# A change to a kernel

A Trainium2 kernel in raw Bass. Each change is traced through the code before it is run; then its result is given, and at the end why.

## The inputs

From the reference program:

~~~python
D_MODEL = 1024
BATCH = 1
SEQ = 256
DEPTH = 2
DEC_BATCH = 8
DEC_SEQ = 8
PAST_LEN = 2048
PAGE_SIZE = 128
D_MIX = D_MODEL
D_SSD = D_MIX // 2
SSD_HEAD_DIM = 64
N_SSD_HEADS = D_SSD // SSD_HEAD_DIM
N_SSD_GROUPS = 2
SSD_HEADS_PER_GROUP = N_SSD_HEADS // N_SSD_GROUPS
D_STATE = 128
CONV_W = 4
CONV_DIM = D_SSD + 2 * N_SSD_GROUPS * D_STATE
D_ATTN = D_MIX - D_SSD
HEAD_DIM = 64
N_Q_HEADS = D_ATTN // HEAD_DIM
N_KV_HEADS = 2
Q_PER_KV = N_Q_HEADS // N_KV_HEADS
KV_DIM = N_KV_HEADS * HEAD_DIM
WINDOW = 128
BLOCK = 128
ROPE_THETA = 10000.0
N_META = 16
META_PAD = (-N_META) % BLOCK
IN_DIM = D_SSD + CONV_DIM + N_SSD_HEADS + D_ATTN + 2 * KV_DIM
D_FF = 2816
N_EXPERTS = 8
TOP_K = 2
MOE_BLOCK = 128
N_DENSE = (DEPTH + 1) // 2
N_MOE = DEPTH // 2
EPS = 1e-6
NEG = -1e30
ATTN_SCALE = HEAD_DIM ** -0.5
kernel_name = 'hymba_ssd_swa_sink_moe_step'
~~~

The reference program's inputs, by name, type and shape:

~~~text
x_prompt: float32 [1, 256, 1024]
x_sample: float32 [8, 8, 1024]
state_ssm: float32 [2, 8, 8, 64, 128]
state_conv: float32 [2, 8, 3, 1024]
cache_meta_k: float32 [2, 8, 16, 2, 64]
cache_meta_v: float32 [2, 8, 16, 2, 64]
cache_win_k: float32 [2, 8, 128, 2, 64]
cache_win_v: float32 [2, 8, 128, 2, 64]
meta_tokens: float32 [16, 1024]
norm_mix_w: float32 [2, 1024]
w_in: float32 [2, 1024, 2312]
conv_w: float32 [2, 4, 1024]
conv_b: float32 [2, 1024]
dt_bias: float32 [2, 8]
a_log: float32 [2, 8]
d_skip: float32 [2, 8]
ssd_norm_w: float32 [2, 512]
q_norm_w: float32 [2, 64]
k_norm_w: float32 [2, 64]
sinks: float32 [2, 8]
attn_norm_w: float32 [2, 512]
w_out: float32 [2, 1024, 1024]
norm_ffn_w: float32 [2, 1024]
w_gate: float32 [1, 1024, 2816]
w_up: float32 [1, 1024, 2816]
w_down: float32 [1, 2816, 1024]
w_router: float32 [1, 1024, 8]
moe_w_gate: float32 [1, 8, 1024, 2816]
moe_w_up: float32 [1, 8, 1024, 2816]
moe_w_down: float32 [1, 8, 2816, 1024]
~~~

## The kernel

This version passes the check below. Parts that the changes do not touch are left out, as marked.

~~~python
from contextlib import ExitStack
import numpy as np
import concourse.bass as bass
from concourse import mybir
F32 = mybir.dt.float32
U32 = mybir.dt.uint32
I32 = mybir.dt.int32
ALU = mybir.AluOpType
ACT = mybir.ActivationFunctionType
AX = mybir.AxisListType
D = 1024
DK = D // 128
LAYERS = 2
META, SEQ = 16, 256
NP = META + SEQ
SB, ST = 8, 8
NT = NP + SB * ST
TILES = ((0, 128), (128, 128), (256, NT - 256))
# ... lines 19 to 21 left out
NCONV = NPAD - 3
S0 = NP + 3
WIN = 128
# ... lines 25 to 33 stand in the diff
RING, SLAB = 11, 2048
GU_SLABS = FC
DOWN_SLABS = FC // 2
FFN_SLABS = GU_SLABS + DOWN_SLABS
IN_SLABS, OUT_SLABS = 10, 4
FOLDED = (0, 6, 3, 6)
# ... lines 40 to 51 left out
def constants():
# ... lines 53 to 57 left out
    def rows(a):
        return np.pad(a, ((0, 128 - a.shape[0]), (0, 0)))
    parts = {"ident": np.eye(128, dtype=np.float32)}
# ... lines 61 to 84 left out
    last = np.concatenate([(j <= i) & (i - j < WIN), np.ones((128, META), bool)], 1)
    parts["mask_c"] = mask(last | (r % 32 >= NP - 256))
    tq, bq = r % ST, r // 32
    w, m, n = np.arange(WIN)[None, :], np.arange(4 * META)[None, :], np.arange(NT - 256)[None, :] - (NP - 256)
    new = [(n >= 0) & (n // ST == bq + 4 * half) & (n % ST <= tq) for half in range(2)]
    parts["mask_s"] = mask(np.concatenate([new[0], np.broadcast_to(w > tq, (128, WIN)), m // META == bq, new[1]], 1))
# ... lines 91 to 96 stand in the diff
        n += a.shape[1]
    return np.ascontiguousarray(np.concatenate(list(parts.values()), 1), dtype=np.float32), at
CONST, CONST_AT = constants()
def bc(ap, axis, n):
    a = ap.unsqueeze(axis)
    shape = list(a.shape)
    shape[axis] = n
    return a.to_broadcast(shape)
GROUP = 4
# ... lines 106 to 111 left out
def weight_loads(a, l):
# ... lines 113 to 116 left out
    rows = w.rearrange("(k p) n -> p k n", p=128)
# ... lines 118 to 120 left out
    for part in range(2):
# ... lines 122 to 147 left out
def hymba_step(nc, a, o):
# ... lines 149 to 158 left out
    with scope:
        def sb(name, cols, dt=F32, rows=128):
            return scope.enter_context(nc.sbuf_tensor(name, [rows, cols], dt))
        def sem(name):
            return scope.enter_context(nc.semaphore(name))
        bank = [scope.enter_context(nc.psum_tensor(f"bank{i}", [128, 512], F32)) for i in range(8)]
# ... lines 165 to 168 left out
        params = sb("params", 128)
        small = sb("small", 512)
        arena_cols = 20736
        arena = sb("arena", arena_cols)
        index8 = sb("index8", 24, U32)
        row_of = sb("row_of", 6, I32)
        more_of = sb("more_of", 6, I32)
# ... lines 176 to 182 stand in the diff
            at, n = CONST_AT[name]
            return const[:, at:at + n]
        ident, halves, turn, cosT, sinT, iota = (C(x) for x in ("ident", "halves", "turn", "cos", "sin", "iota"))
        upper, lower = C("upper"), C("lower")
# ... lines 187 to 260 left out
        squares = [arena[:, at9:at9 + DK * NT].rearrange("p (k t) -> p k t", k=DK) for at9 in (9 * NT + DK * RAWC + DK * NPAD, 9 * NT + DK * RAWC)]
        squares = [squares[0], squares[1], squares[0], squares[0]]
        hidT = arena[:, 0:FC * NT].rearrange("p (f t) -> p f t", f=FC)
        gate_s = [arena[:, FC * NT + i * NT:FC * NT + (i + 1) * NT] for i in range(2)]
# ... lines 265 to 273 stand in the diff
        last_pick = arena[:, 11300:11300 + 3 * SLOTS].rearrange("p (i s) -> p i s", i=3)
        last_rows = arena[0:SLOTS, 8608:8608 + NT]
# ... lines 276 to 284 stand in the diff
            return route[:, i:i + n].rearrange("p (i e) -> p i e", e=w)
        sm = [0]
# ... lines 287 to 310 left out
        ones = sb("ones", 128)
# ... lines 312 to 346 left out
        gu_psum, silu_ready, hid_ready, down_psum = sem("gu_psum"), sem("silu_ready"), sem("hid_ready"), sem("down_psum")
        logit_psum, chosen, gates_exp, count_psum, placed = (sem(x) for x in ("logit_psum", "chosen", "gates_exp", "count_psum", "placed"))
        router_ready, raw_psum, raw_kept, xtok_act = (sem(x) for x in ("router_ready", "raw_psum", "raw_kept", "xtok_act"))
        xg_psum, xg_ready = sem("xg_psum"), sem("xg_ready")
        rows_blank, rows_scattered, xrows_here = (sem(x) for x in ("rows_blank", "rows_scattered", "xrows_here"))
        yT_psum, yT_ready, y_psum, ytok_ready, ytok_free, y_stored = (sem(x) for x in ("yT_psum", "yT_ready", "y_psum", "ytok_ready", "ytok_free", "y_stored"))
        y_here = [sem(f"y_here{i}") for i in range(3)]
        xtok_psum, summed, tokens_stored = (sem(x) for x in ("xtok_psum", "summed", "tokens_stored"))
        last_picked, last_psum, last_ready, last_added = (sem(x) for x in ("last_picked", "last_psum", "last_ready", "last_added"))
# ... lines 356 to 365 left out
        def _(sp):
            xp, xs, mt = a["x_prompt"][0], a["x_sample"].rearrange("b t d -> (b t) d"), a["meta_tokens"]
            sp.dma_start(xtok_in[0:META, 0, :], mt).then_inc(tokens_here, 16)
            sp.dma_start(xtok_in[META:128, 0, :], xp[0:112, :]).then_inc(tokens_here, 16)
            sp.dma_start(xtok_in[:, 1, :], xp[112:240, :]).then_inc(tokens_here, 16)
            sp.dma_start(xtok_in[0:16, 2, :], xp[240:256, :]).then_inc(tokens_here, 16)
            sp.dma_start(xtok_in[16:80, 2, :], xs).then_inc(tokens_here, 16)
            for n, loads in enumerate(fixed):
                if n == 4:
                    sp.dma_start(const[:, 128:], a["const"][:, 128:]).then_inc(const_here, 16)
                if n >= RING:
# ... lines 377 to 390 stand in the diff
                        which, k0, nk, c0, cols = gu_slab(j)
                        w = (a["moe_w_gate"], a["moe_w_up"])[which]
                        dst = slots[s].rearrange("p (k n) -> p k n", k=nk)
                        src = w[0, e, 128 * k0:128 * (k0 + nk), c0:c0 + cols].rearrange("(k p) n -> p k n", p=128)
                    else:
                        r0 = 256 * (j - GU_SLABS)
# ... lines 397 to 407 stand in the diff
                sp.dma_start(yp[0:112, :], x_tok[META:128, 0, :]).then_inc(tokens_stored, 16)
                sp.wait_ge(summed, done + 2)
                sp.dma_start(yp[112:240, :], x_tok[:, 1, :]).then_inc(tokens_stored, 16)
                sp.wait_ge(summed, done + 3)
                sp.dma_start(yp[240:256, :], x_tok[0:16, 2, :]).then_inc(tokens_stored, 16)
# ... lines 413 to 423 stand in the diff
        def _(pool):
            pool.memset(ones[:, :], 1.0).then_inc(set_up, 1)
# ... lines 426 to 428 left out
            with nc.allow_non_contiguous_dma(reason="small tables"):
                def fold_squares(n):
                    sq = squares[n]
                    for k in range(1, FOLDED[n] + 1):
# ... lines 433 to 435 left out
                        nc.gpsimd.tensor_tensor(sq[:, 0, :], sq[:, 0, :], sq[:, k, :], ALU.add).then_inc(squares_added, 1)
# ... lines 437 to 459 left out
                for l in range(LAYERS):
                    if l:
                        pool.wait_ge(hid_ready, 1)
# ... lines 463 to 487 left out
                    for name, t in (("k", ktok), ("v", vtok)):
                        def rows(ap):
                            return ap.rearrange("w g d -> w (g d)")
                        pool.dma_start(rows(o[f"p_meta_{name}"][l, 0]), t[0:META, 0, :]).then_inc(outputs_stored, 16)
                        pool.dma_start(rows(o[f"p_win_{name}"][l, 0, 0:112]), t[16:128, 1, :]).then_inc(outputs_stored, 16)
                        pool.dma_start(rows(o[f"p_win_{name}"][l, 0, 112:128]), t[0:16, 2, :]).then_inc(outputs_stored, 16)
                        for b in range(SB):
                            pool.dma_start(rows(o[f"s_win_{name}"][l, b, WIN - ST:WIN]), t[16 + 8 * b:24 + 8 * b, 2, :]).then_inc(outputs_stored, 16)
                    def load_states(pr):
                        pool.dma_start(h0[pr], a["state_ssm"][l, :, 2 * pr:2 * pr + 2].rearrange("b h p n -> (h p) b n")).then_inc(h0_here[pr], 16)
                    def batch_blocks(g):
                        nc.gpsimd.tensor_tensor(Bexp[0:80, :, :], bc(Btok[0:80, 2, 128 * g:128 * g + 128], 1, SB), bc(C("batch")[0:80, :], 2, 128), ALU.mult).then_inc(Bexp_ready, 1)
# ... lines 500 to 509 left out
                    if l:
# ... lines 511 to 515 left out
                        nc.gpsimd.tensor_tensor(router[:, :, 0:EXPERTS], wdt, bc(params[:, r0:r0 + DK], 2, EXPERTS), ALU.mult).then_inc(router_ready, 1)
                    pool.wait_ge(tok_ready, 5 * l + 2)
                    batch_blocks(0)
                    for pr in range(4):
# ... lines 520 to 524 left out
                            batch_blocks(1)
                        pool.wait_ge(sstate_ready, 2 * (n + 1))
# ... lines 527 to 533 stand in the diff
                        if i or c:
# ... lines 535 to 543 stand in the diff
                    for i, (t0, n) in enumerate(TILES):
                        for c in range(2):
                            if paced:
                                pool.wait_ge(gu_psum, 2 * FC + 2 * GROUPS * (EXPERTS - 1) + 7 + 2 * i + c)
# ... lines 548 to 563 stand in the diff
            pool.wait_ge(outputs_stored, 16 * LAYERS * (2 + 2 * (3 + SB)))
            pool.wait_ge(kv_stored, 32 * LAYERS)
# ... lines 566 to 568 left out
        def _(pe):
# ... lines 570 to 576 left out
            def half_rows(i, half):
                t0, n = TILES[i]
                where = bank[((2, 5, 4), (6, 1, 2))[half][i]]
# ... lines 580 to 582 left out
            def norm_sums(n):
                first = FOLDED[n]
# ... lines 585 to 603 left out
            for l in range(LAYERS):
# ... lines 605 to 867 left out
                def token_rows(out, chunks, i):
                    t0, n = TILES[i]
# ... lines 870 to 1052 left out
                if l == 0:
# ... lines 1054 to 1071 left out
                    for half in range(2):
                        for f in range(FC):
# ... lines 1074 to 1077 left out
                            pe.wait_ge(hid_ready, f + 1)
                            for i in range(4):
                                if half and f == 0:
                                    pe.wait_ge(xT_ready, 16 + i + 1)
                                if blk == 0 and i == 3:
                                    pe.wait_ge(hid_ready, FC - 1)
# ... lines 1084 to 1091 left out
            pe.wait_ge(chosen, 1)
            m = R(0)
            for j in range(3):
                nj = TILES[j][1]
                for i in range(j, 3):
                    n = TILES[i][1]
                    after = lower[0:n, LOFF[1] + 128:LOFF[1] + 128 + nj] if i == j else ones[0:n, 0:nj]
                    ins = mm(bank[7][0:nj, 32 + 8 * j:40 + 8 * j], after, m[0:n, i, :], start=(i == j), stop=(i == 2))
            ins.then_inc(count_psum, 1)
            pe.wait_ge(rstd_ready, 4)
            for i, (t0, n) in enumerate(TILES):
# ... lines 1103 to 1108 stand in the diff
            pe.wait_ge(placed, 1)
            for c in range(DK):
# ... lines 1111 to 1132 stand in the diff
                        pe.wait_ge(hid_ready, k * GROUPS + (FC + g - 1))
                    elif g == 1 and not first:
                        pe.wait_ge(ytok_ready, 2 * k)
                    for w in range(2):
                        into = bank[((3, 4), (2, 7))[g % 2][w]]
                        held = [4 * g + 2 * w, 4 * g + 2 * w + 1] if nf == GROUP else [WIDE + w]
                        for j in held:
                            which, k0, nk, c0, cols = gu_slab(j)
                            s = (MOE0 + j) % RING
                            pe.wait_ge(slab_here[s], k * (16 * FFN_SLABS // RING) + (fixed_seen[s] + 16 * (j // RING + 1)))
                            weights = slots[s].rearrange("p (k n) -> p k n", k=nk)
# ... lines 1144 to 1151 stand in the diff
                            owed[0] += 1
                        ins.then_inc(gu_psum, 1)
# ... lines 1154 to 1160 stand in the diff
                    s = (MOE0 + j) % RING
                    if f % 2 == 0:
                        pe.wait_ge(slab_here[s], k * (16 * FFN_SLABS // RING) + (fixed_seen[s] + 16 * (j // RING + 1)))
                    if f % GROUP == 0:
                        pe.wait_ge(hid_ready, k * GROUPS + (FC + f // GROUP + 1))
# ... lines 1166 to 1173 stand in the diff
                        elif c < DK - 1:
                            pay(ins)
# ... lines 1176 to 1206 stand in the diff
            def link(ins):
                step[0] += 1
                ins.then_inc(act_step, 1)
                act.wait_ge(act_step, step[0])
# ... lines 1211 to 1215 left out
            with nc.allow_non_contiguous_dma(reason="small tables"):
                act.dma_start(ident, a["const"][:, 0:128]).then_inc(ident_here, 16)
                prow = conv_[:, 128:256]
                for l in range(LAYERS):
                    r = PARAM_ROWS * l
                    def row(r0, n, src):
# ... lines 1222 to 1230 left out
            def half_rows(i, half):
                act.wait_ge(xtok_psum, 3 * half + i + 1)
                n = TILES[i][1]
                f(x_tok[0:n, i, 512 * half:512 * half + 512], bank[((2, 5, 4), (6, 1, 2))[half][i]][0:n, :], ACT.Copy).then_inc(xtok_act, 1)
            def norm(n, out):
# ... lines 1236 to 1242 left out
                f(out, out, ACT.Exp, scale=-0.5).then_inc(rstd_ready, 1)
            for l in range(LAYERS):
# ... lines 1245 to 1376 left out
                def decays(pr):
                    if pr >= 2:
                        act.wait_ge(ypair_psum, 4 * l + pr - 1)
                    for hh in range(2):
                        h = 2 * pr + hh
                        R, E = decay_rows[:, NT * hh:NT * hh + NT], decay[h % 4]
# ... lines 1383 to 1391 left out
                def states_turned(pr):
# ... lines 1393 to 1395 left out
                    f(h0T[pr % 2][:, 0:4, :], bank[2][:, :].rearrange("p (b n) -> p b n", b=4), ACT.Copy).then_inc(h0T_act, 1)
                def group_norm(g):
# ... lines 1398 to 1403 left out
                    f(rstd_m, rstd_m, ACT.Exp, scale=-0.5).then_inc(mixrstd_ready, 1)
# ... lines 1405 to 1411 left out
                f(rstd_m[:, 0:80], rstd_m[:, 0:80], ACT.Exp, scale=-0.5).then_inc(mixrstd_ready, 1)
# ... lines 1413 to 1425 left out
                if l == 0:
                    silu_table()
                    for c in range(FC):
                        act.wait_ge(gu_psum, 2 * c + 1)
                        if c >= 2:
                            act.wait_ge(hid_ready, c - 1)
                        f(gate_s[c % 2], bank[1 + c % 2][:, 0:NT], ACT.Silu).then_inc(silu_ready, 1)
            for i, half in ((1, 0), (2, 0), (0, 1), (1, 1), (2, 1)):
# ... lines 1434 to 1470 stand in the diff
            step = [0]
            def link(ins):
                step[0] += 1
                ins.then_inc(dve_step, 1)
                dve.wait_ge(dve_step, step[0])
# ... lines 1476 to 1487 left out
            for l in range(LAYERS):
# ... lines 1489 to 1797 left out
                if l == 0:
# ... lines 1799 to 1802 left out
                    for c in range(FC):
                        dve.wait_ge(silu_ready, c + 1)
                        dve.wait_ge(gu_psum, 2 * c + 2)
                        v.tensor_tensor(hidT[:, c, :], gate_s[c % 2], bank[3 + c % 2][:, 0:NT], ALU.mult).then_inc(hid_ready, 1)
                    for i in range(DK):
                        dve.wait_ge(down_psum, i + 1)
                        v.tensor_tensor(xT[:, i, :], xT[:, i, :], bank[(5, 6, 7, 1)[i % 4]][:, 0:NT], ALU.add).then_inc(xT_ready, 1)
# ... lines 1810 to 1824 left out
            lg, top, oh1, oh2, gate, mm_ = R(24), R(48), R(104), R(128), R(152), R(0)
# ... lines 1826 to 1832 left out
            v.tensor_scalar(which[:, 0, :], idx[:, 0, 0:2], nowhere, None, ALU.add)
            link(v.tensor_copy(which[:, 1:3, :], idx[:, 1:3, 0:2]))
            iota8 = bc(iota[:, 0:8], 1, 3)
            v.tensor_tensor(oh1, iota8, which[:, :, 0:1].to_broadcast([128, 3, 8]), ALU.is_equal)
            link(v.tensor_tensor(oh2, iota8, which[:, :, 1:2].to_broadcast([128, 3, 8]), ALU.is_equal))
# ... lines 1838 to 1845 stand in the diff
            dve.wait_ge(count_psum, 2)
# ... lines 1847 to 1861 stand in the diff
            sel = route[:, 300:348].rearrange("p (i c e) -> p i c e", i=3, c=2)
            v.tensor_tensor(sel[:, :, 0, :], row, oh1, ALU.mult)
            link(v.tensor_tensor(sel[:, :, 1, :], row, oh2, ALU.mult))
            link(v.tensor_reduce(route[:, 384:390], route[:, 300:348].rearrange("p (i e) -> p i e", e=8), AX.X, ALU.add))
            link(v.tensor_tensor(route[:, 384:386], route[:, 384:386], aside, ALU.add))
            v.tensor_copy(row_of[:, :], route[:, 384:390]).then_inc(placed, 1)
            dve.wait_ge(router_here, 32)
            dve.wait_ge(xtok_act, 6)
            for i, (t0, n) in enumerate(TILES):
                v.scalar_tensor_tensor(out=hn_tok[0:n, i, :], in0=x_tok[0:n, i, :], scalar=rstd_t[0:n, i:i + 1], in1=w_row[0:n, :], op0=ALU.mult, op1=ALU.mult).then_inc(hn_ready, 1)
            dve.wait_ge(gates_exp, 1)
# ... lines 1873 to 1884 stand in the diff
                if c == 0:
# ... lines 1886 to 1916 stand in the diff
                    cols = slice(512 * half, 512 * half + 512)
                    ins = v.tensor_tensor(x_tok[0:n, i, cols], x_tok[0:n, i, cols], bank[(3, 4, 5, 6, 2, 7)[2 * i + half]][0:n, :], ALU.add)
                    if half == 0:
# ... lines 1920 to 1934 stand in the diff
                dve.wait_ge(tokens_stored, 16 * 4)
                for i in range(3):
# ... lines 1937 to 1954 left out
    arrays, ins, outs = {}, {}, {}
# ... lines 1956 to 1958 left out
        ins[name] = nc.dram_tensor(f"in_{name}", x.shape, F32, kind="ExternalInput").ap()
# ... lines 1960 to 1966 left out
~~~

## The check

Each version is built for the chip and then run in the instruction-level simulator with its race detector on. The run must end, and the outputs must be finite and agree with the reference within bounds. A version can fail by a data race, a semaphore race, a deadlock, NaN or inf, wrong values, a read of memory that it has not written, or a refusal by the build. The simulator fills memory that was never written with NaN and refuses most reads of bytes that still belong to an earlier tile.

## Change 1, to the kernel above

~~~diff
--- before.py
+++ after.py
@@ -25,9 +25,13 @@
 FF = 2816
 FC = FF // 128
 EXPERTS = 8
-SLOTS = 108
+SLOTS = 112
 ROUTED = NT - META
-PASSES = -(-ROUTED // SLOTS)
+PASSES = 3
+ROWS_OF_RANK = (108, 112, 100, 96, 90, 86, 82, 78)
+RANK_AT = (0, 7, 1, 6, 2, 5, 4, 3)
+ROWS_AT = tuple(ROWS_OF_RANK[r] for r in RANK_AT)
+FIRST_KEY = 4096.0
 EPS = 1e-6
 NEG = -1e30
 PAST = 2048
@@ -91,6 +95,13 @@
     parts["batch"] = rows(np.concatenate([np.zeros((NP - 256, SB)), np.kron(np.eye(SB), np.ones((ST, 1)))]).astype(np.float32))
     parts["iota"] = np.tile(np.arange(128, dtype=np.float32), (128, 1))
     parts["expert"] = (np.arange(128)[:, None] % 32 == np.arange(EXPERTS)[None, :]).astype(np.float32)
+    rank = np.zeros((128, 24), np.float32)
+    rank[:, 0:8] = -np.arange(8)
+    rank[:, 0] = FIRST_KEY
+    rank[:, 8:16] = ROWS_OF_RANK
+    rank[:, 16:24] = 8 * rank[:, 8:16]
+    rank[:, 16] += FIRST_KEY
+    parts["rank"] = rank
     at, n = {}, 0
     for name, a in parts.items():
         at[name] = (n, a.shape[1])
@@ -176,7 +187,8 @@
         head_sums_kept = nc.dram_tensor("head_sums_kept", [LAYERS, HEADS, NT], F32, kind="Internal").ap()
         xg_rows = nc.dram_tensor("xg_rows", [(PASSES * EXPERTS + 1) * SLOTS, D], F32, kind="Internal").ap()
         y_rows = nc.dram_tensor("y_rows", [(PASSES * EXPERTS + 1) * SLOTS, D], F32, kind="Internal").ap()
-        crowded = sb("crowded", 1, I32)
+        crowded = sb("crowded", 1 + EXPERTS, I32)
+        order_of = sb("order_of", EXPERTS, U32)
         router_ = sb("router", 32 * DK)
         router = router_[:, :].rearrange("p (k n) -> p k n", k=DK)
         def C(name):
@@ -265,9 +277,8 @@
         rstd_f = rstd_m
         hn_tok = arena[:, 0:3072].rearrange("p (i n) -> p i n", i=3)
         x_tok = arena[:, 3072:6144].rearrange("p (i n) -> p i n", i=3)
-        hid = arena[:, 6144:6144 + FC * SLOTS].rearrange("p (f s) -> p f s", f=FC)
+        hid_ = arena[:, 6144:6144 + FC * SLOTS]
         xg_ = arena[:, 8944:8944 + DK * SLOTS]
-        xg = xg_.rearrange("p (k s) -> p k s", k=DK)
         ytok = arena[0:SLOTS, 9840:9840 + D]
         yT = arena[:, 10864:10864 + DK * SLOTS]
         pick = arena[:, 10864:10864 + 3 * SLOTS].rearrange("p (i s) -> p i s", i=3)
@@ -276,9 +287,10 @@
         xrows = arena[0:SLOTS, 13300:13300 + D]
         blank = arena[0:SLOTS, 10440:10440 + D]
         ysum = arena[:, 14400:14400 + 6 * D].rearrange("p (i c n) -> p i c n", i=3, c=2)
-        gsil = [arena[:, 11760 + GROUP * SLOTS * i:11760 + GROUP * SLOTS * (i + 1)].rearrange("p (f s) -> p f s", f=GROUP) for i in range(2)]
+        gsil = [arena[:, 11760 + GROUP * SLOTS * i:11760 + GROUP * SLOTS * (i + 1)] for i in range(2)]
         route = arena[:, 12700:13100]
         w_row = arena[:, 14400:14400 + D]
+        ranks = arena[:, 13120:13248]
         logitsT = arena[:, 13300:13300 + NT]
         rstd_t = arena[:, 13110:13113]
         def R(i, n=24, w=8):
@@ -377,14 +389,14 @@
                     sp.wait_ge(slab_free, n - RING + 1)
                 for rows, view, src in loads:
                     sp.dma_start(view(slab(n)[rows, :]), src).then_inc(slab_here[n % RING], 16)
-            def expert_rows(k):
+            def expert_rows(k, where):
                 sp.wait_ge(rows_scattered, 16 * 3 * 2)
                 sp.wait_ge(xg_psum, 2 * k + 4)
-                sp.dma_start(xrows, xg_rows[SLOTS:, :].rearrange("(k s) d -> k s d", s=SLOTS)[k]).then_inc(xrows_here, 16)
-            def expert_slabs(k, e, rows=True):
+                sp.dma_start(xrows, xg_rows.rearrange("(k s) d -> k s d", s=SLOTS)[where]).then_inc(xrows_here, 16)
+            def expert_slabs(k, e, rows_at):
                 for j in range(FFN_SLABS):
-                    if j == 18 and rows:
-                        expert_rows(k)
+                    if j == 18 and rows_at is not None:
+                        expert_rows(k, rows_at)
                     s = (MOE0 + j) % RING
                     sp.wait_ge(slab_free, k * FFN_SLABS + (MOE0 + j - RING + 1))
                     if j < GU_SLABS:
@@ -397,11 +409,14 @@
                         dst = slots[s].rearrange("p (r n) -> p r n", r=2)
                         src = a["moe_w_down"][0, e, r0:r0 + 256, :].rearrange("(r p) n -> p r n", p=128)
                     sp.dma_start(dst, src).then_inc(slab_here[s], 16)
-            with sp.Fori(0, EXPERTS - 1) as e:
-                expert_slabs(e, e)
-            expert_slabs(EXPERTS - 1, EXPERTS - 1, rows=False)
-            sp.wait_ge(placed, 2)
-            fullest = sp.value_load(crowded[0:1, 0:1], min_val=0, max_val=NT)
+            for k in range(EXPERTS):
+                if k:
+                    sp.wait_ge(placed, 3)
+                    e = sp.value_load(crowded[0:1, 1 + RANK_AT[k]:2 + RANK_AT[k]], min_val=0, max_val=EXPERTS - 1)
+                else:
+                    e = 0
+                expert_slabs(k, e, RANK_AT[k + 1] if k < EXPERTS - 1 else None)
+            fullest = sp.value_load(crowded[0:1, 0:1], min_val=0, max_val=8 * NT)
             yp, ys = o["y_prompt"][0], o["y_sample"].rearrange("b t d -> (b t) d")
             def outputs(done):
                 sp.wait_ge(summed, done + 1)
@@ -413,11 +428,11 @@
                 sp.dma_start(ys, x_tok[16:80, 2, :]).then_inc(tokens_stored, 16)
             outputs(0)
             sp.wait_ge(tokens_stored, 16 * 4)
-            with sp.If(fullest > SLOTS):
-                expert_rows(EXPERTS - 1)
+            with sp.If(fullest > 0):
+                expert_rows(EXPERTS - 1, EXPERTS)
                 with sp.Fori(1, PASSES) as b:
                     with sp.Fori(0, EXPERTS) as e:
-                        expert_slabs(b * EXPERTS + e, e)
+                        expert_slabs(b * EXPERTS + e, e, b * EXPERTS + e + 1)
                 outputs(3)
                 sp.wait_ge(tokens_stored, 16 * 8)
         @block.gpsimd
@@ -527,7 +542,7 @@
                         pool.dma_start(o["s_ssm"][l, :, 2 * pr:2 * pr + 2].rearrange("b h p n -> (h p) b n"), h0[pr]).then_inc(states_stored[n % 2], 16)
                     fold_squares(2 * l + 1)
                 pool.dma_start(w_row, a["norm_ffn_w"][1].partition_broadcast(128)).then_inc(router_here, 16)
-                pool.wait_ge(placed, 3)
+                pool.wait_ge(placed, 4)
                 pool.wait_ge(hn_ready, 27)
                 for i, (t0, n) in enumerate(TILES):
                     for c in range(2):
@@ -535,9 +550,9 @@
                             pool.wait_ge(gu_psum, 2 * FC + 2 * i + c)
                         pool.indirect_dma_start(out=xg_rows, out_offset=bass.IndirectOffsetOnAxis(ap=row_of[0:n, 2 * i + c:2 * i + c + 1], axis=0),
                                                 in_=hn_tok[0:n, i, :], in_offset=None).then_inc(rows_scattered, 16)
-                def expert_rows(k, stored):
+                def expert_rows(k, where, stored):
                     pool.wait_ge(ytok_ready, 2 * k + 2)
-                    pool.dma_start(y_rows.rearrange("(k s) d -> k s d", s=SLOTS)[k], ytok).then_inc(y_stored, 16)
+                    pool.dma_start(y_rows.rearrange("(k s) d -> k s d", s=SLOTS)[where], ytok).then_inc(y_stored, 16)
                     pool.wait_ge(y_stored, 16 * stored + 16)
                     pool.sem_inc(ytok_free, 1)
                 def rows_back(rows, paced=False):
@@ -548,16 +563,16 @@
                             pool.indirect_dma_start(out=ysum[0:n, i, c, :], out_offset=None, in_=y_rows,
                                                     in_offset=bass.IndirectOffsetOnAxis(ap=rows[0:n, 2 * i + c:2 * i + c + 1], axis=0)).then_inc(y_here[i], 16)
                 pool.sem_inc(ytok_free, 1)
-                with pool.Fori(0, EXPERTS - 1) as e:
-                    expert_rows(e, e)
+                for k in range(EXPERTS - 1):
+                    expert_rows(k, RANK_AT[k], k)
                 rows_back(row_of, paced=True)
                 pool.sem_inc(ytok_free, 1)
-                fullest = pool.value_load(crowded[0:1, 0:1], min_val=0, max_val=NT)
-                with pool.If(fullest > SLOTS):
+                fullest = pool.value_load(crowded[0:1, 0:1], min_val=0, max_val=8 * NT)
+                with pool.If(fullest > 0):
                     with pool.Fori(1, PASSES) as b:
                         with pool.Fori(0, EXPERTS) as e:
-                            expert_rows(b * EXPERTS + e, b * EXPERTS + e - 1)
-                    pool.wait_ge(placed, 4)
+                            expert_rows(b * EXPERTS + e, b * EXPERTS + e, b * EXPERTS + e - 1)
+                    pool.wait_ge(placed, 5)
                     rows_back(more_of)
                     for i in range(3):
                         pool.wait_ge(y_here[i], 64)
@@ -1103,6 +1118,10 @@
                 ins = mm(bank[0][0:n, 400 + i:401 + i], rstd_f[0:1, t0:t0 + n], ones[0:1, 0:1], start=True, stop=True)
             ins.then_inc(count_psum, 1)
             half_rows(0, 1)
+            for i in range(3):
+                n = TILES[i][1]
+                ins = mm(bank[7][:, 56:64], ones[0:n, :], m[0:n, i, :], start=(i == 0), stop=(i == 2))
+            ins.then_inc(count_psum, 1)
             half_rows(1, 1)
             pe.wait_ge(xtok_act, 1)
             half_rows(2, 1)
@@ -1111,22 +1130,24 @@
                 if c % 4 == 0:
                     pe.wait_ge(xtok_act, 3 + 3 * (c // 4))
                 for i, (t0, n) in enumerate(TILES):
-                    ins = mm(bank[(0, 5, 4, 3)[c // 2]][:, SLOTS * (c % 2):SLOTS * (c % 2) + SLOTS], x_tok[0:n, i, 128 * c:128 * c + 128], pick[0:n, i, :], start=(i == 0), stop=(i == 2))
+                    ins = mm(bank[(0, 5, 4, 3)[c // 2]][:, ROWS_AT[0] * (c % 2):ROWS_AT[0] * (c % 2) + ROWS_AT[0]], x_tok[0:n, i, 128 * c:128 * c + 128], pick[0:n, i, 0:ROWS_AT[0]], start=(i == 0), stop=(i == 2))
                     if i < 2:
                         pay(ins)
                 if c % 2:
                     ins.then_inc(xg_psum, 1)
             pe.wait_ge(placed, 2)
-            def turn_rows(k):
+            def turn_rows(k, rows):
                 pe.wait_ge(xrows_here, 16 * k + 16)
                 for c in range(DK):
-                    ins = nc.tensor.transpose(bank[c // 4][:, SLOTS * (c % 4):SLOTS * (c % 4) + SLOTS], xrows[:, 128 * c:128 * c + 128], ident[0:SLOTS, 0:SLOTS])
+                    ins = nc.tensor.transpose(bank[c // 4][:, rows * (c % 4):rows * (c % 4) + rows], xrows[0:rows, 128 * c:128 * c + 128], ident[0:rows, 0:rows])
                     if c % 4 == 3:
                         ins.then_inc(xg_psum, 1)
                     else:
                         pay(ins)
-            def expert_pass(k, first=False, last=False):
+            def expert_pass(k, rows, rows_next, first=False):
                 pe.wait_ge(xg_ready, 2 * k + 2)
+                xg = xg_[:, 0:DK * rows].rearrange("p (k s) -> p k s", k=DK)
+                hid = hid_[:, 0:FC * rows].rearrange("p (f s) -> p f s", f=FC)
                 for g in range(GROUPS):
                     nf = min(GROUP, FC - GROUP * g)
                     if g >= 2:
@@ -1144,8 +1165,8 @@
                             for fi in range(nf):
                                 for c in range(nk):
                                     for half in range(2):
-                                        rows, col = slice(64 * half, 64 * half + 64), 128 * fi + 64 * half
-                                        ins = mm(into[rows, SLOTS * fi:SLOTS * fi + SLOTS], weights[:, c, col:col + 64], xg[:, k0 + c, :],
+                                        part, col = slice(64 * half, 64 * half + 64), 128 * fi + 64 * half
+                                        ins = mm(into[part, rows * fi:rows * fi + rows], weights[:, c, col:col + 64], xg[:, k0 + c, :],
                                                  start=(k0 + c == 0 and fi == 0), stop=(k0 + c == DK - 1), skip_group_check=True)
                                     if fi < nf - 1 or c < nk - 1:
                                         pay(ins)
@@ -1154,7 +1175,7 @@
                 if first:
                     pe.wait_ge(last_picked, 1)
                     for i, (t0, n) in enumerate(TILES):
-                        ins = nc.tensor.transpose(bank[0][0:SLOTS, t0:t0 + n], last_pick[0:n, i, :], ident[0:n, 0:n])
+                        ins = nc.tensor.transpose(bank[0][0:ROWS_AT[-1], t0:t0 + n], last_pick[0:n, i, 0:ROWS_AT[-1]], ident[0:n, 0:n])
                     ins.then_inc(last_psum, 1)
                 for f in range(FC):
                     j = GU_SLABS + f // 2
@@ -1166,8 +1187,8 @@
                     weights = slots[s].rearrange("p (r n) -> p r n", r=2)[:, f % 2, :]
                     for c in range(DK):
                         for half in range(2):
-                            rows, col = slice(64 * half, 64 * half + 64), 128 * c + 64 * half
-                            ins = mm(bank[5 + c // 4][rows, SLOTS * (c % 4):SLOTS * (c % 4) + SLOTS], weights[:, col:col + 64], hid[:, f, :],
+                            part, col = slice(64 * half, 64 * half + 64), 128 * c + 64 * half
+                            ins = mm(bank[5 + c // 4][part, rows * (c % 4):rows * (c % 4) + rows], weights[:, col:col + 64], hid[:, f, :],
                                      start=(f == 0 and c % 4 == 0), stop=(f == FC - 1), skip_group_check=True)
                         if f == FC - 1 and c % 4 == 3:
                             ins.then_inc(yT_psum, 1)
@@ -1176,31 +1197,32 @@
                     owed[0] += f % 2
                 if first:
                     pe.wait_ge(last_ready, 1)
-                if not last:
-                    turn_rows(k)
+                if rows_next:
+                    turn_rows(k, rows_next)
                 pe.wait_ge(ytok_free, k + 1)
                 pe.wait_ge(yT_ready, 2 * k + 2)
                 for c in range(DK):
-                    ins = nc.tensor.transpose(bank[(2, 7)[c // 4]][0:SLOTS, 128 * (c % 4):128 * (c % 4) + 128], yT[:, SLOTS * c:SLOTS * c + SLOTS], ident)
+                    ins = nc.tensor.transpose(bank[(2, 7)[c // 4]][0:rows, 128 * (c % 4):128 * (c % 4) + 128], yT[:, rows * c:rows * c + rows], ident)
                     if c % 4 == 3:
                         ins.then_inc(y_psum, 1)
                     else:
                         pay(ins)
                 assert owed[0] == 0
-            fullest = pe.value_load(crowded[0:1, 0:1], min_val=0, max_val=NT)
-            for e in range(EXPERTS):
-                expert_pass(e, e == 0, e == EXPERTS - 1)
+            for k in range(EXPERTS):
+                expert_pass(k, ROWS_AT[k], ROWS_AT[k + 1] if k < EXPERTS - 1 else 0, first=(k == 0))
             pe.wait_ge(ytok_ready, 2 * EXPERTS)
             for i, (t0, n) in enumerate(TILES):
                 for half in range(2):
-                    mm(bank[(3, 4, 5, 6, 2, 7)[2 * i + half]][0:n, :], last_rows[:, t0:t0 + n], ytok[:, 512 * half:512 * half + 512], start=True, stop=True).then_inc(last_psum, 1)
-            with pe.If(fullest > SLOTS):
+                    mm(bank[(3, 4, 5, 6, 2, 7)[2 * i + half]][0:n, :], last_rows[0:ROWS_AT[-1], t0:t0 + n], ytok[0:ROWS_AT[-1], 512 * half:512 * half + 512], start=True, stop=True).then_inc(last_psum, 1)
+            pe.wait_ge(placed, 3)
+            fullest = pe.value_load(crowded[0:1, 0:1], min_val=0, max_val=8 * NT)
+            with pe.If(fullest > 0):
                 pe.wait_ge(last_added, 3)
                 pe.wait_ge(summed, 3)
-                turn_rows(EXPERTS - 1)
+                turn_rows(EXPERTS - 1, SLOTS)
                 with pe.Fori(1, PASSES) as b:
                     with pe.Fori(0, EXPERTS) as e:
-                        expert_pass(b * EXPERTS + e)
+                        expert_pass(b * EXPERTS + e, SLOTS, SLOTS)
         @block.scalar
         def _(act):
             step = [0]
@@ -1434,37 +1456,36 @@
                 half_rows(i, half)
             act.wait_ge(chosen, 2)
             f(R(96, 3, 1)[:, :, 0], R(96, 3, 1)[:, :, 0], ACT.Exp).then_inc(gates_exp, 1)
-            def rows_turned(k):
+            def rows_turned(k, rows):
                 act.wait_ge(xg_psum, 2 * k + 5)
-                f(xg_[:, 0:4 * SLOTS], bank[0][:, 0:4 * SLOTS], ACT.Copy).then_inc(xg_ready, 1)
-            def expert_pass(k, last=False):
+                f(xg_[:, 0:4 * rows], bank[0][:, 0:4 * rows], ACT.Copy).then_inc(xg_ready, 1)
+            def expert_pass(k, rows, rows_next):
                 for g in range(GROUPS):
                     nf = min(GROUP, FC - GROUP * g)
                     act.wait_ge(gu_psum, 2 * k * GROUPS + (2 * FC + 2 * g + 1))
                     act.wait_ge(hid_ready, k * GROUPS + (FC + g - 1))
-                    f(gsil[g % 2][:, 0:nf, :], bank[(3, 2)[g % 2]][:, 0:nf * SLOTS].rearrange("p (f s) -> p f s", f=nf), ACT.Silu).then_inc(silu_ready, 1)
+                    f(gsil[g % 2][:, 0:nf * rows], bank[(3, 2)[g % 2]][:, 0:nf * rows], ACT.Silu).then_inc(silu_ready, 1)
                 act.wait_ge(yT_psum, 2 * k + 1)
-                f(yT[:, 0:4 * SLOTS], bank[5][:, 0:4 * SLOTS], ACT.Copy).then_inc(yT_ready, 1)
-                if not last:
-                    rows_turned(k)
+                f(yT[:, 0:4 * rows], bank[5][:, 0:4 * rows], ACT.Copy).then_inc(yT_ready, 1)
+                if rows_next:
+                    rows_turned(k, rows_next)
                 act.wait_ge(y_psum, 2 * k + 1)
-                f(ytok[:, 0:512], bank[2][0:SLOTS, :], ACT.Copy).then_inc(ytok_ready, 1)
+                f(ytok[0:rows, 0:512], bank[2][0:rows, :], ACT.Copy).then_inc(ytok_ready, 1)
             silu_table()
             for c in range(DK):
                 act.wait_ge(xg_psum, c // 2 + 1)
                 p = PARAM_ROWS + R_FFN + c
-                ins = f(xg[:, c, :], bank[(0, 5, 4, 3)[c // 2]][:, SLOTS * (c % 2):SLOTS * (c % 2) + SLOTS], ACT.Identity, scale=params[:, p:p + 1])
+                ins = f(xg_[:, ROWS_AT[0] * c:ROWS_AT[0] * c + ROWS_AT[0]], bank[(0, 5, 4, 3)[c // 2]][:, ROWS_AT[0] * (c % 2):ROWS_AT[0] * (c % 2) + ROWS_AT[0]], ACT.Identity, scale=params[:, p:p + 1])
             ins.then_inc(xg_ready, 2)
-            act.wait_ge(placed, 2)
-            with act.Fori(0, EXPERTS - 1) as e:
-                expert_pass(e)
-            expert_pass(EXPERTS - 1, last=True)
-            fullest = act.value_load(crowded[0:1, 0:1], min_val=0, max_val=NT)
-            with act.If(fullest > SLOTS):
-                rows_turned(EXPERTS - 1)
+            for k in range(EXPERTS):
+                expert_pass(k, ROWS_AT[k], ROWS_AT[k + 1] if k < EXPERTS - 1 else 0)
+            act.wait_ge(placed, 3)
+            fullest = act.value_load(crowded[0:1, 0:1], min_val=0, max_val=8 * NT)
+            with act.If(fullest > 0):
+                rows_turned(EXPERTS - 1, SLOTS)
                 with act.Fori(1, PASSES) as b:
                     with act.Fori(0, EXPERTS) as e:
-                        expert_pass(b * EXPERTS + e)
+                        expert_pass(b * EXPERTS + e, SLOTS, SLOTS)
         @block.vector
         def _(dve):
             v = nc.vector
@@ -1838,8 +1859,10 @@
             v.tensor_tensor(mm_, oh1, oh2, ALU.add).then_inc(chosen, 1)
             ex, g1, g2 = R(96, 3, 1), R(100, 3, 1), R(88, 3, 1)
             link(v.tensor_tensor(ex, top[:, :, 1:2], top[:, :, 0:1], ALU.subtract))
-            base, row, over, slot0 = R(200), R(224), R(248), R(176)
-            link(v.tensor_scalar(base, iota8, float(SLOTS), None, ALU.mult))
+            row, over, slot0 = R(224), R(248), R(176)
+            total, key, sorted_key, rank, room, moved, is_last, base = (ranks[:, 8 * i:8 * i + 8] for i in range(8))
+            above, at_rank = (x.rearrange("p (e r) -> p e r", e=8) for x in (ranks[:, 64:128], route[:, 300:364]))
+            tie, rows_of_rank, fullest_key = (C("rank")[:, 8 * i:8 * i + 8] for i in range(3))
             dve.wait_ge(count_psum, 1)
             v.scalar_tensor_tensor(out=gate[:, 0:2, :], in0=bank[7][:, 32:48].rearrange("p (i e) -> p i e", i=2), scalar=1.0, in1=mm_[:, 0:2, :], op0=ALU.add, op1=ALU.mult)
             link(v.scalar_tensor_tensor(out=gate[0:80, 2, :], in0=bank[7][0:80, 48:56], scalar=1.0, in1=mm_[0:80, 2, :], op0=ALU.add, op1=ALU.mult))
@@ -1847,15 +1870,37 @@
             v.tensor_copy(rstd_t[:, 0:2], bank[0][:, 400:402])
             link(v.tensor_copy(rstd_t[0:80, 2:3], bank[0][0:80, 402:403]))
             for i, (t0, n) in enumerate(TILES):
-                ins = v.tensor_scalar(pick[0:n, i, :], iota[0:n, 1:SLOTS + 1], gate[0:n, i, 0:1], rstd_t[0:n, i:i + 1], ALU.is_equal, ALU.mult)
+                ins = v.tensor_scalar(pick[0:n, i, 0:ROWS_AT[0]], iota[0:n, 1:ROWS_AT[0] + 1], gate[0:n, i, 0:1], rstd_t[0:n, i:i + 1], ALU.is_equal, ALU.mult)
             ins.then_inc(placed, 1)
             v.tensor_copy(slot0[:, 0:2, :], bank[7][:, 32:48].rearrange("p (i e) -> p i e", i=2))
-            link(v.tensor_copy(slot0[0:80, 2, :], bank[7][0:80, 48:56]))
-            link(v.tensor_tensor(route[0:1, 350:358], slot0[0:1, 0, :], mm_[0:1, 0, :], ALU.add))
-            link(v.tensor_reduce(route[0:1, 380:381], route[0:1, 350:358], AX.X, ALU.max))
+            v.tensor_copy(slot0[0:80, 2, :], bank[7][0:80, 48:56])
+            dve.wait_ge(count_psum, 3)
+            link(v.tensor_copy(total, bank[7][:, 56:64]))
+            v.tensor_tensor(ex, ex, rstd_t.unsqueeze(2), ALU.mult).then_inc(chosen, 1)
+            link(v.scalar_tensor_tensor(out=key, in0=total, scalar=8.0, in1=tie, op0=ALU.mult, op1=ALU.add))
+            v.tensor_tensor(above, bc(key, 1, 8), bc(key, 2, 8), ALU.is_gt).then_inc(placed, 1)
+            link(v.max(sorted_key, key))
+            link(v.max_index(order_of[:, :], sorted_key, key))
+            v.tensor_copy(crowded[0:1, 1:1 + EXPERTS], order_of[0:1, :])
+            link(v.tensor_tensor(sorted_key[0:1, :], sorted_key[0:1, :], fullest_key[0:1, :], ALU.subtract))
+            link(v.tensor_reduce(route[0:1, 380:381], sorted_key[0:1, :], AX.X, ALU.max))
+            link(v.tensor_scalar(route[0:1, 380:381], route[0:1, 380:381], 0.0, None, ALU.max))
             v.tensor_copy(crowded[0:1, 0:1], route[0:1, 380:381]).then_inc(placed, 1)
-            v.tensor_tensor(ex, ex, rstd_t.unsqueeze(2), ALU.mult).then_inc(chosen, 1)
-            link(v.tensor_tensor(row, slot0, base, ALU.add))
+            link(v.tensor_reduce(rank, above, AX.X, ALU.add))
+            link(v.tensor_tensor(at_rank, bc(iota[:, 0:8], 1, 8), bc(rank, 2, 8), ALU.is_equal))
+            link(v.tensor_tensor(at_rank, at_rank, bc(rows_of_rank, 1, 8), ALU.mult))
+            link(v.tensor_reduce(room, at_rank, AX.X, ALU.add))
+            link(v.tensor_tensor(over, slot0, bc(room, 1, 3), ALU.is_ge))
+            v.tensor_scalar(room, room, -1.0, float(SLOTS), ALU.mult, ALU.add)
+            v.tensor_scalar(is_last, rank, float(RANK_AT[-1]), None, ALU.is_equal)
+            link(v.tensor_tensor(moved, iota[:, 0:8], rank, ALU.subtract))
+            v.tensor_scalar(base, rank, float(SLOTS), None, ALU.mult)
+            link(v.scalar_tensor_tensor(out=moved, in0=moved, scalar=float(SLOTS), in1=room, op0=ALU.mult, op1=ALU.add))
+            link(v.tensor_tensor(row, slot0, bc(base, 1, 3), ALU.add))
+            v.tensor_tensor(lg, over, bc(moved, 1, 3), ALU.mult)
+            link(v.tensor_tensor(over, over, bc(room, 1, 3), ALU.mult))
+            v.tensor_tensor(row, row, lg, ALU.add)
+            link(v.tensor_tensor(slot0, slot0, over, ALU.add))
             for b in range(1, PASSES):
                 link(v.tensor_scalar(over, slot0, float(SLOTS * b), float(SLOTS * (EXPERTS - 1)), ALU.is_ge, ALU.mult))
                 link(v.tensor_tensor(row, row, over, ALU.add))
@@ -1873,12 +1918,16 @@
             link(v.tensor_scalar(g1, ex, 1.0, None, ALU.add))
             link(v.reciprocal(g1, g1))
             link(v.tensor_tensor(g2, ex, g1, ALU.mult))
-            g_last = [route[:, 350 + 3 * i:353 + 3 * i] for i in range(3)]
-            v.tensor_tensor(g_last[0], oh1[:, :, EXPERTS - 1], g1[:, :, 0], ALU.mult)
-            link(v.tensor_tensor(g_last[1], oh2[:, :, EXPERTS - 1], g2[:, :, 0], ALU.mult))
-            link(v.tensor_tensor(g_last[2], g_last[0], g_last[1], ALU.add))
+            slot_last, g_last = route[:, 350:353], route[:, 353:356]
+            v.tensor_tensor(lg, oh1, g1.to_broadcast([128, 3, 8]), ALU.mult)
+            link(v.tensor_tensor(top, oh2, g2.to_broadcast([128, 3, 8]), ALU.mult))
+            v.tensor_tensor(over, gate, bc(is_last, 1, 3), ALU.mult)
+            link(v.tensor_tensor(lg, lg, top, ALU.add))
+            v.tensor_reduce(slot_last, over, AX.X, ALU.add)
+            link(v.tensor_tensor(lg, lg, bc(is_last, 1, 3), ALU.mult))
+            link(v.tensor_reduce(g_last, lg, AX.X, ALU.add))
             for i, (t0, n) in enumerate(TILES):
-                ins = v.tensor_scalar(last_pick[0:n, i, :], iota[0:n, 1:SLOTS + 1], gate[0:n, i, EXPERTS - 1:EXPERTS], g_last[2][0:n, i:i + 1], ALU.is_equal, ALU.mult)
+                ins = v.tensor_scalar(last_pick[0:n, i, 0:ROWS_AT[-1]], iota[0:n, 1:ROWS_AT[-1] + 1], slot_last[0:n, i:i + 1], g_last[0:n, i:i + 1], ALU.is_equal, ALU.mult)
             ins.then_inc(last_picked, 1)
             def weighted_rows(i, c, ready):
                 n = TILES[i][1]
@@ -1886,31 +1935,29 @@
                     dve.wait_ge(y_here[i], ready)
                 g = (g1, g2)[c]
                 return v.scalar_tensor_tensor(out=x_tok[0:n, i, :], in0=ysum[0:n, i, c, :], scalar=g[0:n, i, :], in1=x_tok[0:n, i, :], op0=ALU.mult, op1=ALU.add)
-            def rows_turned(k):
+            def rows_turned(k, rows):
                 dve.wait_ge(xg_psum, 2 * k + 6)
-                v.tensor_copy(xg_[:, 4 * SLOTS:8 * SLOTS], bank[1][:, 0:4 * SLOTS]).then_inc(xg_ready, 1)
-            def expert_pass(k, first=False, last=False):
+                v.tensor_copy(xg_[:, 4 * rows:8 * rows], bank[1][:, 0:4 * rows]).then_inc(xg_ready, 1)
+            def expert_pass(k, rows, rows_next, first=False, last=False):
                 for g in range(GROUPS):
                     nf = min(GROUP, FC - GROUP * g)
                     dve.wait_ge(silu_ready, k * GROUPS + (FC + g + 1))
                     dve.wait_ge(gu_psum, 2 * k * GROUPS + (2 * FC + 2 * g + 2))
-                    v.tensor_tensor(hid[:, GROUP * g:GROUP * g + nf, :], gsil[g % 2][:, 0:nf, :], bank[(4, 7)[g % 2]][:, 0:nf * SLOTS].rearrange("p (f s) -> p f s", f=nf), ALU.mult).then_inc(hid_ready, 1)
+                    v.tensor_tensor(hid_[:, GROUP * rows * g:GROUP * rows * g + nf * rows], gsil[g % 2][:, 0:nf * rows], bank[(4, 7)[g % 2]][:, 0:nf * rows], ALU.mult).then_inc(hid_ready, 1)
                     if last and 2 <= g < 5:
                         for c in range(2):
                             link(weighted_rows(g - 2, c, 32))
                 if first:
                     dve.wait_ge(last_psum, 1)
-                    v.tensor_copy(last_rows, bank[0][0:SLOTS, 0:NT]).then_inc(last_ready, 1)
+                    v.tensor_copy(last_rows[0:ROWS_AT[-1], :], bank[0][0:ROWS_AT[-1], 0:NT]).then_inc(last_ready, 1)
                 dve.wait_ge(yT_psum, 2 * k + 2)
-                v.tensor_copy(yT[:, 4 * SLOTS:8 * SLOTS], bank[6][:, 0:4 * SLOTS]).then_inc(yT_ready, 1)
-                if not last:
-                    rows_turned(k)
+                v.tensor_copy(yT[:, 4 * rows:8 * rows], bank[6][:, 0:4 * rows]).then_inc(yT_ready, 1)
+                if rows_next:
+                    rows_turned(k, rows_next)
                 dve.wait_ge(y_psum, 2 * k + 2)
-                v.tensor_copy(ytok[:, 512:1024], bank[7][0:SLOTS, :]).then_inc(ytok_ready, 1)
-            expert_pass(0, first=True)
-            with dve.Fori(1, EXPERTS - 1) as e:
-                expert_pass(e)
-            expert_pass(EXPERTS - 1, last=True)
+                v.tensor_copy(ytok[0:rows, 512:1024], bank[7][0:rows, :]).then_inc(ytok_ready, 1)
+            for k in range(EXPERTS):
+                expert_pass(k, ROWS_AT[k], ROWS_AT[k + 1] if k < EXPERTS - 1 else 0, first=(k == 0), last=(k == EXPERTS - 1))
             for i, (t0, n) in enumerate(TILES):
                 for half in range(2):
                     dve.wait_ge(last_psum, 2 + 2 * i + half)
@@ -1920,15 +1967,15 @@
                         ins.then_inc(last_added, 1)
                     else:
                         ins.then_inc(summed, 1)
-            fullest = dve.value_load(crowded[0:1, 0:1], min_val=0, max_val=NT)
-            with dve.If(fullest > SLOTS):
-                rows_turned(EXPERTS - 1)
+            fullest = dve.value_load(crowded[0:1, 0:1], min_val=0, max_val=8 * NT)
+            with dve.If(fullest > 0):
+                rows_turned(EXPERTS - 1, SLOTS)
                 with dve.Fori(1, PASSES) as b:
                     with dve.Fori(0, EXPERTS) as e:
-                        expert_pass(b * EXPERTS + e)
+                        expert_pass(b * EXPERTS + e, SLOTS, SLOTS)
                 rows, main, past = route[:, 384:390], route[:, 360:366], route[:, 366:372]
                 link(v.tensor_scalar(main, rows, float(EXPERTS * SLOTS), None, ALU.is_lt))
-                link(v.tensor_scalar(past, rows, float(-(EXPERTS - 1) * SLOTS), None, ALU.add))
+                link(v.tensor_scalar(past, rows, float(-RANK_AT[-1] * SLOTS), None, ALU.add))
                 link(v.tensor_tensor(past, past, main, ALU.mult))
                 link(v.tensor_tensor(rows, rows, past, ALU.subtract))
                 v.tensor_copy(more_of[:, :], rows).then_inc(placed, 1)
~~~

### Trace

1. The hunks, in order.
- Constants: `SLOTS` 108 to 112, `PASSES = 3`, per-rank row counts; `ROWS_AT` = (108, 78, 112, 82, 100, 86, 96, 90).
- `const` gains 24 columns `rank`; `crowded` grows to 9 I32; new `order_of` (U32); `ranks` at arena 13120:13248.
- `hid_`, `xg_`, `gsil` become flat views cut by `rows`.
- SP: first-pass loop unrolled, expert number loaded from `crowded` after `placed` 3; `xrows` read from block `where`.
- Pool: waits `placed` 4 and 5; `y_rows` block `RANK_AT[k]`.
- PE: new totals matmul into `bank[7][:, 56:64]`, third `count_psum`; shapes by `rows`; `fullest` loaded late.
- ACT: `wait_ge(placed, 2)` before the passes removed, `placed` 3 after them.
- DVE: ranking code, one more `placed` increment, new `last_pick` inputs, `past` uses `RANK_AT[-1]`.

2. Does 112 still fit the arena views? `hid_` 6144+2464 = 8608, where `last_rows` starts; it ends at 8944, where `xg_` starts; `xg_` ends at 9840, `ytok` at 10864, `yT` at 11760, `gsil` at 12656, under `route` 12700. `pick` ends at 11200, `last_pick` covers 11300:11636. `ranks` lies between `rstd_t` (13113) and `xrows` (13300). PSUM: 4×112 = 448 ≤ 512 columns. All views abut or clear.

3. Do the `placed` values match? All increments are on DVE, whose queue the Trainium skill, page "PSUM — Partial Sum Buffer", calls strict FIFO: `pick` 1, `above` 2, `crowded[0:1, 0:1]` 3, `row_of` 4, `more_of` 5. Pool waits 4 and 5; SP, PE and ACT wait 3 before loading `crowded`. `crowded[0:1, 1:9]` is written by an instruction without increment, three linked instructions before the one giving 3. Each wait names one increment.

4. Is the new totals matmul safe in bank 7? It writes `bank[7][:, 56:64]` after `half_rows(0, 1)`, with no wait of its own. DVE reads `bank[7][:, 32:48]` and `48:56` for `gate` after `count_psum` 1, and again for `slot0` after `placed` 1, both before `dve.wait_ge(count_psum, 3)`. The same PSUM page says two engines on one bank and quadrant collide even at disjoint columns. Between the first count and the new matmul PE has `wait_ge(rstd_ready, 4)` and any waits inside `half_rows`, whose body is left out. The `slot0` copies come after `count_psum` 2, as does the new matmul, so only a wait on DVE inside `half_rows(0, 1)` could order them; `placed` 1 is waited later and precedes the `slot0` copies anyway. Different bytes, same bank: a collision is possible by the printed lines, depending on timing.

5. Bank 0 in the passing code shows a similar window: the `rstd` matmuls write 400:403, DVE reads them, and PE rewrites bank 0 only after `placed` 1. That one is ordered, so it gives no cover for step 4. The first expert write to bank 7 (g = 1) follows `pe.wait_ge(placed, 2)`; `above` follows the linked copy of `total`, which follows the `slot0` copies. That later reuse is closed by `placed` 2.

6. What went with ACT's removed `wait_ge(placed, 2)`? ACT's first Silu waits `gu_psum`, raised by matmuls issued after PE's `placed` 2. The order is kept through PE.

7. Neighbours on DVE. `slot0` copies are covered by the link on `total`. `above` and `max` read `key`, linked. `sorted_key` is overwritten after the linked `max_index`. `rank` reads `above`, several links later. `room` is rewritten in place after the linked `is_ge`; `moved` reads it after the link on `moved`. `base` is read by `row` after the link on the second `moved`. `lg` is written, then `over` linked, then `row += lg`. In the tail, `over = gate*is_last` precedes a link and `slot_last` precedes two. `at_rank` (route 300:364) is dead before `sel` overwrites it. `lg` and `top` are overwritten after `ex` was formed under link. No unlinked read-after-write is printed. `gate` and `slot0` partitions 80:128 of tile 2: `slot0` was read whole by the passing code; `gate` is now read whole, and only `[0:n]` of `slot_last` is used.

8. Ranking values. `key` = 8·total − e, expert 0 has 8·total + 4096; at most 8·320 < 4096, so expert 0 has rank 0 and keys are distinct. `above[e][r]` = key[r] > key[e], so `rank[e]` counts larger keys. Overflow flag for rank r ≥ 1: 8·total − e − 8·rows > 0; total = rows+1 gives 8 − e ≥ 1, total = rows gives −e < 0. Correct. Overflow row: slot + rank·112 + (e − rank)·112 + (112 − room) = e·112 + shifted slot, plus 112·7 from the loop, landing in block 8+e. Capacity for e.g. rank 1: 112+224 = 336 ≥ 320. For expert 0: 108+224 = 332.

9. Stale rows: `ytok` is stored whole, 112 rows, while only `rows` are written. On k = 0 rows 108:112 hold earlier arena data from `hidT`, going to `y_rows` rows that no index names. `xrows` loads 112 rows of a block; the blanking lines are left out. Block 3 of `y_rows` (`RANK_AT[-1]`) is gathered in `rows_back(row_of)` without being stored, as block 7 was before; which blocks are blanked stands in lines left out. If blanking is keyed to block 7 rather than 3, unwritten DRAM is read; the printed lines do not decide it.

10. SP prefetch. `expert_rows(k)` at j = 18 waits `rows_scattered` 96 and `xg_psum` 2k+4, unchanged. For k = 1 `placed` 3 is long met. Where = `RANK_AT[k+1]` matches the expert loaded at k+1. In the overflow loop the last `where` is 24, inside 25 blocks. Seven `value_load`s plus `fullest` on SP consume registers; the Trainium skill does not say the limit. `value_load` of `fullest` on SP has lost its own wait but follows the `placed` 3 waits.

11. Bank reuse with varying `rows`. `start` at fi = 0 clears bits for the whole bank on the written quadrants, both halves carry it, so changed widths are harmless. `turn_rows` into banks 0 and 1 and the copies out keep their waits. `ytok` store versus ACT's next write is held by `ytok_free` through PE. Pool paced waits on `gu_psum` keep their counts. `past` for main rows of block 3 maps to rows below 112... `rows - (rows − 336)` = 336 for every main row, the first row of block 3, the unstored block, as 7·108 was before.

12. Weighing. Space, counts and arithmetic close. The open points are the bank-7 overlap of step 4, different bytes and timing-dependent, the unseen blanking of block 3, and register use on SP. The riskiest new access is the totals matmul; the later bank-7 reuse is closed by `placed` 2, but the matmul itself has no printed order against DVE's `gate` and `slot0` reads. That holds on every schedule as a missing order and is met before the gather from block 3. The forecast is a PSUM bank conflict.

Verdict before the run: it fails with a data race (chance of passing: 42 in 100).

### Result

The version failed with a data race.

~~~text
PsumBankConflict: PSUM bank conflict (core 0): DVE READ(bank7) and the earlier PE WRITE(bank7) both use PSUM bank 7, partitions 0-31, and nothing orders them: the earlier instruction is PE instruction #1893 and engine DVE is only synchronized with PE instructions through #1883.
Prior Instruction I-4626 :  PE Matmult out=[dt.float32@bank7_set+56:[[512, 128], [1, 8]]] in=[dt.float32@arena_set+12716:[[20736, 80], [1, 8]], dt.float32@ones_set:[[128, 80], [1, 128]]] start_tensor_calc=False stop_tensor_calc=True tile_size=(128, 128) tile_position=(0, 0)  update:S[count_psum]++1
Current Instruction I-16900 : DVE TensorScalarPtr wait:S[count_psum]>=1 out=[dt.float32@arena_set+12852:[[20736, 128], [1, 16]]] in=[dt.float32@bank7_set+32:[[512, 128], [1, 16]], 1, dt.float32@arena_set+12700:[[20736, 128], [1, 16]]] op0=AluOpType.add reverse0=False op1=AluOpType.mult reverse1=False apply_transpose=False is_tensor_scalar_addr=False is_scalar_tensor_tensor=True is_tensor_tensor_scan=False negate_second_output=False 
~~~

## Trying a fix

Step 4 found it: the matmul into `bank[7][:, 56:64]` (PE instruction #1893) has no order against DVE's `gate` read of `bank7` at +32, which waits only for `count_psum` 1. Issued before that increment, it precedes every such read; the third count then goes.

~~~diff
--- before.py
+++ after.py
@@ -1113,4 +1113,7 @@
                     after = lower[0:n, LOFF[1] + 128:LOFF[1] + 128 + nj] if i == j else ones[0:n, 0:nj]
                     ins = mm(bank[7][0:nj, 32 + 8 * j:40 + 8 * j], after, m[0:n, i, :], start=(i == j), stop=(i == 2))
+            for i in range(3):
+                n = TILES[i][1]
+                ins = mm(bank[7][:, 56:64], ones[0:n, :], m[0:n, i, :], start=(i == 0), stop=(i == 2))
             ins.then_inc(count_psum, 1)
             pe.wait_ge(rstd_ready, 4)
@@ -1119,8 +1122,4 @@
             ins.then_inc(count_psum, 1)
             half_rows(0, 1)
-            for i in range(3):
-                n = TILES[i][1]
-                ins = mm(bank[7][:, 56:64], ones[0:n, :], m[0:n, i, :], start=(i == 0), stop=(i == 2))
-            ins.then_inc(count_psum, 1)
             half_rows(1, 1)
             pe.wait_ge(xtok_act, 1)
@@ -1875,5 +1874,4 @@
             v.tensor_copy(slot0[:, 0:2, :], bank[7][:, 32:48].rearrange("p (i e) -> p i e", i=2))
             v.tensor_copy(slot0[0:80, 2, :], bank[7][0:80, 48:56])
-            dve.wait_ge(count_psum, 3)
             link(v.tensor_copy(total, bank[7][:, 56:64]))
             v.tensor_tensor(ex, ex, rstd_t.unsqueeze(2), ALU.mult).then_inc(chosen, 1)
~~~

`count_psum` 1 now follows the totals as well as the counts, so both `gate` and `slot0` reads come after every write to columns 32:64. The totals' `start` clears bits only after the count groups have closed, and their sums stay. `count_psum` ends at 2, the highest value that is still waited for. The next writes to bank 7 follow `placed` 2. The main remaining risk is the blanking of block 3 of `y_rows`, which is not printed. Chance of passing: 71 in 100.

The patched version passed the check.

The pass bears out that the missing order was the fault that the check reported; the patched version was not run on a chip. The patch cures the fault and keeps the totals matmul. What it gives up is an overlap: DVE's `gate` read now also waits for the totals. Left in its old place, in bank 7 and with DVE's waits unchanged, the matmul would have to wait for a DVE increment that follows the `slot0` copies and does not depend on `total`; as the code stands, `placed` 1 precedes those copies and `placed` 2 depends on `total`.

## Why change 1 failed

The rule comes from the message and from the Trainium skill, page "PSUM — Partial Sum Buffer": two engines in one bank and quadrant collide even on disjoint columns, with an error status and wrong reads. A chip can meet this when the two accesses overlap in time (not run).

Before the change those DVE reads were safe because PE next wrote bank 7 in the expert pass, after `pe.wait_ge(placed, 2)`.

The trace in hindsight. The verdict before the run was right. Step 4 decided it. Its doubt rested on the left-out body of `half_rows`; the message settles it, since no wait there orders the pair.

Step 1 is false in the last two values of `ROWS_AT`: `RANK_AT` ends in 4, 3, so `ROWS_AT` is (108, 78, 112, 82, 100, 86, 90, 96). Step 9 is false in naming `hidT` as the source of the stale rows: `hidT` ends at column 22·336 = 7392, and `ytok` starts at 9840. Step 2 says too much in "All views abut or clear": `pick` and `last_pick` lie inside the columns of `yT`, as they did before the change, and are kept apart from it in time, since PE reads both before it raises the `yT_psum` count that the first write of `yT` waits for. None of these slips bore on the result. The capacities of step 8 hold: the overflow slot is shifted by 112 − room, so 224 rows follow `room` for each rank.

Steps 9 and 10 rested on left-out lines or an unknown limit. The patched version touches neither the blanking nor SP's `value_load`s, and it passed, so likely neither is a fault in the simulator.

To carry over. When a new matmul is placed in spare columns of a PSUM bank, list every other engine's access to that bank in the quadrants that the matmul writes, not just those columns, and find the wait or chain of waits that orders each against it. Where its inputs are ready early enough, issuing it before the increment that those reads already wait for gives that order without a new wait.
